# A change to a kernel

A Trainium2 kernel in Tile for eight cores. Each change is traced through the code before it is run; then its result is given, and at the end why.

## The inputs

From the reference program:

~~~python
D_MODEL = 1024
BATCH = 1
SEQ = 512
DEPTH = 1
LRU_WIDTH = 1024
LRU_HEADS = 16
LRU_HEAD_DIM = LRU_WIDTH // LRU_HEADS
LRU_CONV = 4
LRU_C = 8.0
HYENA_WIDTH = 1024
HYENA_ORDER = 2
HYENA_CONV = 3
FILTER_EMB = 33
FILTER_BANDS = (FILTER_EMB - 1) // 2
FILTER_HIDDEN = 64
DECAY_FAST = 0.3
DECAY_SLOW = 1.5
DECAY_TARGET = 1e-2
N_BRANCHES = 2
IN_COLS = 2 * LRU_WIDTH + (HYENA_ORDER + 1) * HYENA_WIDTH + N_BRANCHES * D_MODEL
N_EXPERTS = 16
CAPACITY_FACTOR = 2
D_FF_EXPERT = 2 * D_MODEL
EPS = 1e-6
kernel_name = "hybrid_rglru_hyena_ecmoe_encoder"
~~~

The reference program's inputs, by name, type and shape, before any split over the cores:

~~~text
x: bfloat16 [1, 512, 1024]
g_mix: bfloat16 [1, 1024]
w_in: bfloat16 [1, 1024, 7168]
conv_a_w: bfloat16 [1, 4, 1024]
conv_a_b: bfloat16 [1, 1024]
lru_w_r: bfloat16 [1, 2, 16, 64, 64]
lru_b_r: bfloat16 [1, 2, 1024]
lru_w_i: bfloat16 [1, 2, 16, 64, 64]
lru_b_i: bfloat16 [1, 2, 1024]
lru_lambda: bfloat16 [1, 2, 1024]
w_a_out: bfloat16 [1, 1024, 1024]
conv_b_w: bfloat16 [1, 3, 3072]
conv_b_b: bfloat16 [1, 3072]
filt_w1: bfloat16 [1, 33, 64]
filt_b1: bfloat16 [1, 64]
filt_w2: bfloat16 [1, 64, 64]
filt_b2: bfloat16 [1, 64]
filt_w3: bfloat16 [1, 64, 4096]
filt_freq: bfloat16 [1, 2, 64]
filt_bias: bfloat16 [1, 2, 1024]
w_b_out: bfloat16 [1, 1024, 1024]
w_o: bfloat16 [1, 1024, 1024]
g_ffn: bfloat16 [1, 1024]
w_router: bfloat16 [1, 1024, 16]
w_gate: bfloat16 [1, 16, 1024, 2048]
w_up: bfloat16 [1, 16, 1024, 2048]
w_down: bfloat16 [1, 16, 2048, 1024]
g_final: bfloat16 [1024]
~~~

## The kernel

This version passes the check below. Parts that the changes do not touch are left out, as marked.

~~~python
import math
import ml_dtypes
import numpy as np
import concourse.bass as bass
from concourse import mybir
ALL = ("core_a", "core_b", "hbm")
BF = mybir.dt.bfloat16
FH = mybir.dt.float16
F32 = mybir.dt.float32
ACT = mybir.ActivationFunctionType
ALU = mybir.AluOpType
AX = mybir.AxisListType
EPS = 1e-6
SQ = 8.0
CONTIG = "R (a b) f -> S (R a) b f"
GROUPS = [list(range(8))]
XS = 64.0
DEPTH = 3
def input_shard_spec():
    return {
        "conv_a_w": (None, None, ALL),
        "conv_a_b": (None, ALL),
# ... lines 23 to 28 left out
        "w_a_out": (None, None, ALL),
        "w_b_out": (None, None, ALL),
        "w_o": (None, None, ALL),
        "w_gate": (None, ALL, None, None),
        "w_up": (None, ALL, None, None),
        "w_down": (None, ALL, None, None),
    }
def _consts():
    n = np.arange(512)
    ph = 2.0 * np.pi * (((2 * n[:, None] + 1) * (2 * n[None, :] + 1)) % 4096) / 4096.0
    dft = np.cos(ph).reshape(4, 128, 512).transpose(1, 0, 2).reshape(128, 2048).astype(np.float16)
    ident = np.eye(128).astype(np.float16)
    identb = np.eye(128).astype(ml_dtypes.bfloat16)
    tri = (np.arange(128)[:, None] < np.arange(128)[None, :]).astype(np.float16)
    al = (np.pi * (2 * n + 1) / 2048.0).reshape(4, 128).T
    t = n.reshape(4, 128).T
    sgn = np.where(np.arange(128) % 2 == 0, 1.0, -1.0)[:, None]
    cf = np.concatenate(
        [np.cos(al) / 32.0, np.sin(al) / 32.0, -np.sin(al) / 32.0, -t / 511.0, sgn], 1
    ).astype(np.float32)
    cf2 = np.concatenate([np.eye(128), np.tile(np.arange(64)[None, :], (128, 1))], 1).astype(np.float32)
    tt = np.linspace(0.0, 1.0, 512)
    w = 2.0 * math.pi / 512 * n
    f = np.linspace(1e-4, 15, 16)
    z = np.concatenate([tt[:, None], np.cos(w[:, None] * f), -np.sin(w[:, None] * f)], 1)
    z = np.ascontiguousarray(np.concatenate([z, np.ones((512, 1))], 1).T).astype(np.float32)
    dl = np.abs(np.linspace(math.log(1e-2) / 1.5, math.log(1e-2) / 0.3, 1024)).astype(np.float32)
    eye = (np.eye(512) * XS).astype(np.float16)
    dcy = np.concatenate([-tt[:, None] * dl[None, :], -(tt + 1.0 / 511)[:, None] * dl[None, :]], 0)
    dcy = np.exp(dcy).reshape(2, 4, 128, 8, 128).transpose(3, 2, 0, 1, 4).reshape(1024, 1024).astype(np.float16)
    return dict(
        dec=dcy, dft=dft, ident=ident, identb=identb, tri=tri, cf=cf, cf2=cf2, z=z, eye=eye
    )
def kernel(tc, ins, outs):
    nc = tc.nc
    out = outs[0]
    cd = {k: nc.inline_tensor(a, name=f"cst_{k}") for k, a in _consts().items()}
    pid = nc.sync.partition_id()
    pidv = nc.vector.partition_id()
    with (
        tc.sbuf_pool(name="big", bufs=1) as bigp,
        tc.sbuf_pool(name="cst", bufs=1) as cp,
        tc.psum_pool(name="ps", bufs=8) as pp,
    ):
        def ps(shape=(128, 512), dt=F32):
            return pp.tile(list(shape), dt, name="ps")
        def big(kb, shape, dt, name):
            return bigp.tile(list(shape), dt, name=name, offset=int(kb * 1024))
        def sm(shape, dt, name):
            return cp.tile(list(shape), dt, name=name)
        S, A, P = nc.sync, nc.scalar, nc.gpsimd
        V, T = nc.vector, nc.tensor
        ET = mybir.EngineType
        with tc.manual_schedule(engines={ET.PE, ET.Activation, ET.DVE, ET.Pool, ET.SP}):
            x_sb = big(0, [128, 4, 1024], BF, "x_sb")
            xv = ins["x"][0].rearrange("(t p) d -> p t d", p=128)
            ident = sm([128, 128], FH, "ident")
            identb = sm([128, 128], BF, "identb")
            zt = big(30, [34, 512], F32, "zt")
            w1b = sm([34, 64], BF, "w1b")
            w2b = sm([65, 64], BF, "w2b")
            fqb = sm([65, 2, 64], BF, "fqb")
            prA = sm([16, 128], BF, "prA")
            prB = sm([32, 128], BF, "prB")
            cf = sm([128, 17], F32, "cf")
            pre = sm([128, 1], F32, "pre")
            zero = sm([128, 512], FH, "zero")
            tri = sm([128, 128], FH, "tri")
            iota = sm([128, 64], FH, "iota")
            cf2 = sm([128, 192], F32, "cf2")
            gfin = sm([64, 1024], BF, "gfin")
            nhalf = sm([128, 4], F32, "nhalf")
            V.memset(pre[:], 0.0)
            V.memset(zero[:], 0.0)
            V.memset(prA[:], 0.0)
            V.memset(prB[:], 0.0)
            w_in = big(16, [128, 7, 8, 128], BF, "w_in")
            wv = ins["w_in"][0].rearrange("(k p) (g c) -> p k g c", p=128, c=1024)
            def load_win(g):
                S.dma_start(out=w_in[:, g], in_=wv[:, :, g, bass.ds(pid * 128, 128)])
            own = lambda ap3: ap3[:, :, bass.ds(pid * 128, 128)]
            def warm(n):
                d = ps()
                for _ in range(n):
                    T.matmul(d[:], zero[:, 0:128], zero[:], start=True, stop=True)
            h1 = big(40, [65, 512], F32, "h1")
            h2 = big(42, [64, 513], FH, "h2")
            lwc = sm([128, 2, 2, 64], BF, "lwc")
            fb = sm([1, 256], BF, "fb")
            for t in range(4):
                S.dma_start(out=x_sb[:, t, :], in_=xv[:, t, :])
            A.dma_start(out=zt[:], in_=cd["z"][:, :])
            A.dma_start(out=w2b[0:64, :], in_=ins["filt_w2"][0])
            nc.scalar.activation(pre[:], pre[:], ACT.Sin)
            P.dma_start(out=fqb[:], in_=ins["filt_freq"][0:1].broadcast_to([65, 2, 64]))
            P.dma_start(out=w1b[0:33, :], in_=ins["filt_w1"][0])
            P.dma_start(out=w1b[33:34, :], in_=ins["filt_b1"][:, :])
            P.dma_start(out=w2b[64:65, :], in_=ins["filt_b2"][:, :])
            P.dma_start(out=ident[:], in_=cd["ident"][:, :])
            P.dma_start(out=prA[0:8, :], in_=ins["g_mix"][0].rearrange("(k p) -> k p", k=8))
            P.memset(nhalf[:], -0.5)
            P.memset(h1[64:65, :], 1.0)
            P.dma_start(out=prA[8:10, :], in_=ins["lru_lambda"][0])
            P.dma_start(out=cf[:], in_=cd["cf"][:, :])
            P.memset(h2[:, 512:513], 0.0)
            S.dma_start(
                out=prB[9:18, :],
                in_=ins["conv_b_w"][0].rearrange("k (g c) -> (k g) c", c=1024)[:, bass.ds(pid * 128, 128)],
            )
            S.dma_start(
                out=prB[18:21, :],
                in_=ins["conv_b_b"][0].rearrange("(g c) -> g c", g=3)[:, bass.ds(pid * 128, 128)],
            )
            load_win(2)
            S.dma_start(out=prB[0:4, :], in_=ins["conv_a_w"][0])
            S.dma_start(out=prB[4:5, :], in_=ins["conv_a_b"][:, :])
            S.dma_start(out=prB[5:7, :], in_=ins["lru_b_r"][0])
            S.dma_start(out=prB[7:9, :], in_=ins["lru_b_i"][0])
            load_win(0)
            w3b = sm([64, 4, 128], BF, "w3b")
            S.dma_start(out=w3b[:], in_=own(ins["filt_w3"][0].rearrange("h (q c) -> h q c", q=4)))
            dec = big(44, [128, 2, 4, 128], FH, "dec")
            S.dma_start(out=dec[:].rearrange("p d t c -> p (d t c)"), in_=cd["dec"][bass.ds(pid * 128, 128), :])
            dft = big(32, [128, 2, 4, 512], FH, "dft")
            S.dma_start(out=dft[:, 0].rearrange("p b c -> p (b c)"), in_=cd["dft"][:, :])
            for g in (3, 4, 1, 5, 6):
                load_win(g)
            wa = sm([128, 8, 128], BF, "wa")
            wb = sm([128, 8, 128], BF, "wb")
            wo = sm([128, 8, 128], BF, "wo")
            wr = sm([128, 16], BF, "wr")
            sel = sm([128, 4, 64], FH, "sel")
            for tl, nm in ((wb, "w_b_out"), (wa, "w_a_out"), (wo, "w_o")):
                S.dma_start(out=tl[:], in_=ins[nm][0].rearrange("(p k) c -> p k c", p=128))
            S.dma_start(out=wr[:], in_=ins["w_router"][0, bass.ds(pid * 128, 128), :])
            S.dma_start(
                out=sel[:], in_=cd["eye"][:, :].rearrange("(t p) c -> p t c", p=128)[:, :, bass.ds(pid * 64, 64)]
            )
            MAGIC = 12582912.0
            w1 = sm([34, 64], F32, "w1")
            w2 = sm([65, 64], F32, "w2")
            mu = [big(88, [64, 512], F32, "mu"), big(88, [64, 512], F32, "mu")]
            mv = [big(90, [64, 512], F32, "mv"), big(90, [64, 512], F32, "mv")]
            def reduce_arg(l, mps):
                V.tensor_scalar(mv[l][:], mps[:], MAGIC, MAGIC, op0=ALU.add, op1=ALU.subtract)
                V.tensor_tensor(mu[l][:], mps[:], mv[l][:], op=ALU.subtract)
            warm(9)
            V.scalar_tensor_tensor(w1[:], w1b[:], 1.0 / (2.0 * math.pi), fqb[0:34, 0], op0=ALU.mult, op1=ALU.mult)
            mp0 = ps((64, 512))
            T.matmul(mp0[:], w1[:], zt[:], start=True, stop=True)
            xnT = big(8, [128, 8, 512], FH, "xnT")
            ss = sm([128, 4], F32, "ss")
            rs = sm([128, 4], F32, "rs")
            xn = big(56, [128, 4, 1024], FH, "xn")
            jks = [big(64 + 2 * t, [128, 1024], BF, "jk") for t in range(4)]
            for t in range(3):
                nc.scalar.activation(jks[t][:], x_sb[:, t, :], ACT.Square, accum_out=ss[:, t : t + 1])
            pca = sm([128, 16], F32, "pca")
            warm(9)
            V.scalar_tensor_tensor(
                jks[3][:], x_sb[:, 3, :], 1.0, x_sb[:, 3, :], op0=ALU.mult, op1=ALU.mult, accum_out=ss[:, 3:4]
            )
            V.tensor_scalar(rs[:], ss[:], 1.0 / 1024, EPS, op0=ALU.mult, op1=ALU.add)
            P.tensor_tensor(rs[:], rs[:], nhalf[:], op=ALU.pow)
            for gi, nm in enumerate(("lru_w_r", "lru_w_i")):
                P.dma_start(out=lwc[:, gi], in_=ins[nm][0].rearrange("d h i j -> (h i) d j"))
            P.dma_start(out=fb[:], in_=ins["filt_bias"][0].rearrange("(a n) c -> a (n c)", a=1))
            V.tensor_copy(identb[:], ident[:])
            p_ps = ps((128, 16), BF)
            T.transpose(p_ps[:], prA[:], identb[0:16, 0:16])
            reduce_arg(0, mp0)
            V.scalar_tensor_tensor(w2[:], w2b[:], 1.0 / (2.0 * math.pi), fqb[:, 1], op0=ALU.mult, op1=ALU.mult)
            nc.scalar.activation(h1[0:64, :], mu[0][:], ACT.Sin, scale=6.283185)
            V.tensor_copy(pca[:], p_ps[:])
            tps = [ps((128, 2, 512), FH) for _ in range(4)]
            mp1 = ps((64, 512))
            for t in range(4):
                V.tensor_scalar(xn[:, t, :], x_sb[:, t, :], rs[:, t : t + 1], None, op0=ALU.mult)
                for k in range(8):
                    T.transpose(
                        tps[k // 2][:, k % 2, t * 128 : t * 128 + 128], xn[:, t, k * 128 : k * 128 + 128], ident[:]
                    )
                if t == 1:
                    T.matmul(mp1[:], w2[:], h1[:], start=True, stop=True)
            pc = sm([128, 32], F32, "pc")
            pb_ps = ps((128, 32), BF)
            T.transpose(pb_ps[:], prB[:], identb[0:32, 0:32])
            for k in range(8):
                if k in (2, 5, 7):
                    nc.scalar.activation(xnT[:, k, :], tps[k // 2][:, k % 2], ACT.Copy, scale=pca[:, k : k + 1])
                else:
                    V.tensor_scalar(xnT[:, k, :], tps[k // 2][:, k % 2], pca[:, k : k + 1], None, op0=ALU.mult)
                if k == 1:
# ... lines 222 to 245 left out
            def proj(g):
                p = ps()
                for k in range(8):
                    T.matmul(p[:], w_in[:, g, k, :], xnT[:, k, :], start=(k == 0), stop=(k == 7))
                return p
            def convb_mm(i):
                p = ps()
                for k in range(3):
                    T.matmul(p[:], dg[:, 4 + 3 * k + i, :], hyp[:, i, k : k + 512], start=(k == 0), stop=(k == 2))
                return p
            def convb_out(i, p, dst):
                if i == 0:
                    nc.scalar.activation(dst, p[:], ACT.Identity, bias=pc[:, 18:19])
                else:
                    nc.scalar.activation(dst, p[:], ACT.Identity, bias=cb16[:, i : i + 1], scale=1.0 / 16)
            w3v = w3b[:].rearrange("h (n d) c -> h d n c", n=2)
            pq = big(48, [128, 2, 4, 256], FH, "pq")
            def fmm(t):
                fps = ps()
                fv = fps[:].rearrange("p (d n c) -> p d n c", d=2, n=2)
                for d in range(2):
                    T.matmul(fv[:, d], h2[:, t * 128 + d : t * 128 + d + 128], w3v[:, d], start=True, stop=True)
                return fv
            def fdve(t, fv):
                hd = big(52 + 2 * (t % 2), [128, 2, 2, 128], FH, "hd")
                V.tensor_tensor(hd[:], fv, dec[:, :, t, None, :].broadcast_to([128, 2, 2, 128]), op=ALU.mult)
                hdf = hd[:].rearrange("p d n c -> p d (n c)")
                if t == 0:
                    V.tensor_tensor(hdf[0:1, 0], hdf[0:1, 0], fb[:], op=ALU.add)
                V.tensor_tensor(pq[:, 0, t, :], hdf[:, 0], hdf[:, 1], op=ALU.add)
                V.tensor_tensor(pq[:, 1, t, :], hdf[:, 1], hdf[:, 0], op=ALU.subtract)
            def s_half(t):
                V.tensor_scalar(dft[:, 1, t, :], dft[:, 0, t, ::-1], cf[:, 16:17], None, op0=ALU.mult)
# ... lines 279 to 312 left out
            def spec(f):
                kp = ps()
                for a in range(2):
                    for t in range(4):
                        T.matmul(
                            kp[:, a * 256 : a * 256 + 256],
                            dft[:, a, t, f * 128 : f * 128 + 128],
                            pq[:, a, t, :],
                            start=(t == 0),
                            stop=(t == 3),
                        )
                return kp
            def rot(f, kp):
                k1 = big(92 + 2 * (f % 2), [128, 512], F32, "k1")
                nc.scalar.activation(k1[:, 0:256], kp[:, 0:256], ACT.Copy, scale=cf[:, f : f + 1])
                nc.scalar.activation(k1[:, 256:512], kp[:, 0:256], ACT.Copy, scale=cf[:, 4 + f : 5 + f])
                V.scalar_tensor_tensor(
                    kre[:, f, :], kp[:, 256:512], cf[:, 8 + f : 9 + f], k1[:, 0:256], op0=ALU.mult, op1=ALU.add
                )
                V.scalar_tensor_tensor(
                    kim[:, f, :], kp[:, 256:512], cf[:, f : f + 1], k1[:, 256:512], op0=ALU.mult, op1=ALU.add
                )
            def tr_z(zc):
                tps = ps((128, 512), FH)
                for t in range(4):
                    T.transpose(tps[:, t * 128 : t * 128 + 128], zc[:, t * 128 : t * 128 + 128], ident[:])
                zT = big(85, [128, 512], FH, "zT")
                V.tensor_copy(zT[:], tps[:])
                return zT
            def fwd(hf, zT):
                up_ = ps()
                for a in range(2):
# ... lines 345 to 353 left out
                return up_
            def fwd_out(hf, up_):
                u16 = big(88 + hf, [128, 2, 2, 128], FH, "u16")
                nc.scalar.copy(u16[:].rearrange("p a f c -> p (a f c)"), up_[:])
                return u16
            def spec_mul(n, hf, u16):
                kr = kre[:, None, 2 * hf : 2 * hf + 2, n * 128 : n * 128 + 128].broadcast_to([128, 2, 2, 128])
                ki = kim[:, None, 2 * hf : 2 * hf + 2, n * 128 : n * 128 + 128].broadcast_to([128, 2, 2, 128])
                ta = big(52 + hf, [128, 2, 2, 128], FH, "ta")
                tb = big(54 + hf, [128, 2, 2, 128], FH, "tb")
                y2 = big(90 + hf, [128, 2, 2, 128], FH, "y2")
                V.tensor_tensor(ta[:], u16[:], kr, op=ALU.mult)
                V.tensor_tensor(tb[:], u16[:, ::-1], ki, op=ALU.mult)
                V.tensor_tensor(y2[:, 0], ta[:, 0], tb[:, 0], op=ALU.add)
                V.tensor_tensor(y2[:, 1], ta[:, 1], tb[:, 1], op=ALU.subtract)
                return y2
            def inv(yp, hf, y2):
                for a in range(2):
                    for f in range(2):
                        T.matmul(
                            yp[:],
                            y2[:, a, f, :],
                            dft[:, a, 2 * hf + f, :],
                            start=(hf == 0 and a == 0 and f == 0),
                            stop=(hf == 1 and a == 1 and f == 1),
                        )
# ... lines 380 to 384 left out
            def gate_mm(d, gi):
                gp = ps()
                T.matmul(gp[:], lw[:, d, gi, :], xa[:], start=True, stop=True)
                return gp
            def gate_out(gp, d, gi):
                nc.scalar.activation(
                    (aa, ti)[gi][:, d, :], gp[:], ACT.Tanh, scale=0.5, bias=hb[:, 2 * gi + d : 2 * gi + d + 1]
                )
# ... lines 393 to 420 left out
            for d in range(2):
                nc.scalar.activation(
                    om[:, d, :], aa[:, d, :], ACT.Exp, scale=hs2[:, d : d + 1], bias=hs2[:, d : d + 1]
                )
            V.tensor_scalar(ti[:], ti[:], 1.0, None, op0=ALU.add)
            z1 = big(81, [128, 512], FH, "z1")
            V.tensor_tensor(z1[:], yp[:], gx[:, 0, :], op=ALU.mult)
            pp4 = proj(4)
            zT = tr_z(z1)
            V.tensor_tensor(ti[:], ti[:], xa[:, None, :].broadcast_to([128, 2, 512]), op=ALU.mult)
            for d in range(2):
                nc.scalar.activation(
                    aa[:, d, :], aa[:, d, :], ACT.Exp, scale=hs[:, d : d + 1], bias=hs[:, d : d + 1]
                )
            V.tensor_scalar(om[:], om[:], 1.0, None, op0=ALU.min)
            u0 = fwd(0, zT)
            u1 = fwd(1, zT)
            nc.scalar.copy(hyp[:, 2, 1:513], pp4[:])
            nc.scalar.activation(om16[:], om[:], ACT.Sqrt, scale=-0.25 / 256, bias=quart[:])
            V.memset(om16[:, 0, 0:1], 0.5 / 16)
            V.memset(om16[:, 1, 511:512], 0.5 / 16)
# ... lines 442 to 445 left out
            V.tensor_tensor(ti[:], ti[:], om16[:], op=ALU.mult)
            V.tensor_tensor_scan(hsc[:, 0, :], aa[:, 0, :], ti[:, 0, :], 0.0, op0=ALU.mult, op1=ALU.add)
            y2a = spec_mul(1, 0, u16a)
            y2b = spec_mul(1, 1, u16b)
            convb_out(2, p, gx[:, 1, :])
            nc.scalar.activation(gel[:], pp1[:], ACT.Gelu_apprx_tanh)
            V.tensor_tensor_scan(
                hsc[:, 1, ::-1], aa[:, 1, ::-1], ti[:, 1, ::-1], 0.0, op0=ALU.mult, op1=ALU.add
            )
            pp5 = proj(5)
# ... lines 456 to 458 left out
            ua = big(83, [128, 512], FH, "ua")
            V.tensor_tensor(ua[:], hsc[:, 0, :], hsc[:, 1, :], op=ALU.add)
            V.tensor_tensor(ua[:], ua[:], gel[:], op=ALU.mult)
            ub = big(82, [128, 512], FH, "ub")
            ub_done = V.scalar_tensor_tensor(
                ub[:], yp[:], 1.0 / XS, gx[:, 1, :], op0=ALU.mult, op1=ALU.mult
            )
            nc.scalar.activation(gab[:, 0, :], pp5[:], ACT.Tanh, scale=0.5)
            pp6 = proj(6)
            nc.scalar.activation(gab[:, 1, :], pp6[:], ACT.Tanh, scale=0.5)
            V.tensor_scalar(gab[:], gab[:], 0.5, 0.5, op0=ALU.mult, op1=ALU.add)
            xo = sm([128, 4, 128], FH, "xo")
            xoT = sm([128, 512], FH, "xoT")
            V.tensor_scalar(xo[:], x_sb[:, :, bass.ds(pidv * 128, 128)], 1.0 / XS, None, op0=ALU.mult)
            tps = ps((128, 512), FH)
            for t in range(4):
                T.transpose(tps[:, t * 128 : t * 128 + 128], xo[:, t, :], ident[:])
            nc.scalar.copy(xoT[:], tps[:])
            P.dma_start(out=tri[:], in_=cd["tri"][:, :])
            P.dma_start(out=cf2[:], in_=cd["cf2"][:, :])
            P.dma_start(out=gfin[:], in_=ins["g_final"][None, :].broadcast_to([64, 1024]))
            V.tensor_copy(iota[:], cf2[:, 128:192])
            prC = sm([8, 128], BF, "prC")
            P.dma_start(out=prC[:], in_=ins["g_ffn"][0].rearrange("(k p) -> k p", k=8))
            pg = sm([128, 8], F32, "pg")
            p_ps = ps((128, 8), BF)
            T.transpose(p_ps[:], prC[:], identb[0:8, 0:8])
            V.tensor_copy(pg[:], p_ps[:])
            wrf = sm([128, 16], F32, "wrf")
            V.tensor_scalar(wrf[:], wr[:], pg[:, bass.ds(pidv, 1)], None, op0=ALU.mult)
        def allgather_at(cc, sem, dst, src, pat="R p f -> S p R f"):
            sizes = {"b": 8} if "b" in pat else None
            return cc.remote_dma_broadcast_einops(dst, src, remote_sem=sem, repeat=pat, sizes=sizes)
        def allgather(dst, src, pat="R p f -> S p R f"):
            with tc.collective(replica_groups=GROUPS, shared_outs=[dst], sems=1) as cc:
                inc = allgather_at(cc, cc.sems[0], dst, src, pat)
                cc.wait_inc(cc.sems[0], inc, acquire=[dst])
        uaall = big(19 * 8, [128, 8, 512], FH, "uaall")
        uball = big(20 * 8, [128, 8, 512], FH, "uball")
        keys = []
        for e in range(2):
            for j in range(4):
                keys += [("g", e, j), ("u", e, j)]
        for q in range(2):
            keys += [("d", 0, 0, q), ("d", 1, 0, q)]
        for pc_ in (1, 2):
            keys += [("d", 0, pc_), ("d", 1, pc_)]
        blocks = list(range(12, 19)) + [5, 4, 6, 7, 8, 2, 0, 19, 20, 1] + [12, 13, 14, 15, 5, 4, 6]
        chunks = {}
        inflight = []
        def dep(d, on, why):
            tc.add_manual_dep(
                d.ins,
                on.ins.name,
                mybir.DependencyInfo(mybir.DependencyClass.Sync, mybir.DependencyReason.DATA),
                reason=why,
            )
        def load_h(n, after=None):
            for _ in range(n):
                i, hf = divmod(len(inflight), 2)
                key = keys[i]
                e = key[1]
                wide = key[0] == "d" and key[2] > 0
                if hf == 0:
                    chunks[key] = big(8 * blocks[i], [128, 16, 256] if wide else [128, 8, 512], BF, "wch")
                w = chunks[key]
                if wide:
                    col = 256 + 256 * key[2]
                    src = ins["w_down"][0, e].rearrange("(j p) d -> p j d", p=128)[:, :, col : col + 256]
                elif key[0] == "d":
                    q = key[3]
                    src = ins["w_down"][0, e].rearrange("(j p) d -> p j d", p=128)[:, 8 * q : 8 * q + 8, 0:512]
                else:
                    nm = "w_gate" if key[0] == "g" else "w_up"
                    src = ins[nm][0, e].rearrange("(k p) f -> p k f", p=128)[:, :, key[2] * 512 : key[2] * 512 + 512]
                m = 8 if wide else 4
                d = S.dma_start(out=w[:, m * hf : m * hf + m], in_=src[:, m * hf : m * hf + m])
                if after is not None:
                    dep(d, after, "keep the queues free for an exchange")
                if len(inflight) >= DEPTH:
                    dep(d, inflight[-DEPTH], "bound the weights in flight")
                inflight.append(d)
        load_h(15)
        with tc.collective(replica_groups=GROUPS, shared_outs=[uaall[:], uball[:]], sems=2) as cc:
            inc_a = allgather_at(cc, cc.sems[0], uaall[:], ua[:], CONTIG)
            inc_b = allgather_at(cc, cc.sems[1], uball[:], ub[:], CONTIG)
            cc.wait_inc(cc.sems[0], inc_a, acquire=[uaall[:]])
            cc.wait_inc(cc.sems[1], inc_b, acquire=[uball[:]])
        load_h(4, ub_done)
        mg = big(87, [128, 512], FH, "mg")
        def mix(w, g):
            yps = ps()
            for k in range(8):
                T.matmul(yps[:], w[:, k, :], g[:, k, :], start=(k == 0), stop=(k == 7))
            return yps
        def warm_on(src, n):
            d = ps()
            for _ in range(n):
                T.matmul(d[:], src[:, 0:128], src[:], start=True, stop=True)
        m1 = big(88, [128, 512], F32, "t1")
        m2 = big(90, [128, 512], F32, "t2")
        ya = mix(wa, uaall)
        V.scalar_tensor_tensor(m1[:], ya[:], 16.0 / XS, gab[:, 0, :], op0=ALU.mult, op1=ALU.mult)
        warm_on(ub, 1)
        yb = mix(wb, uball)
        V.tensor_tensor(m2[:], yb[:], gab[:, 1, :], op=ALU.mult)
        mg_done = V.tensor_tensor(mg[:], m1[:], m2[:], op=ALU.add)
        mgall = big(8, [128, 8, 512], FH, "mgall")
        allgather(mgall[:], mg[:], CONTIG)
        load_h(4, mg_done)
        warm_on(mg, 12)
# ... lines 570 to 574 left out
        x1s = big(84, [128, 512], FH, "x1s")
        with tc.manual_schedule(engines={ET.PE}):
            xT = ps()
            for k in range(8):
                T.matmul(xT[:], wo[:, k, :], mgall[:, k, :], start=(k == 0), stop=False)
            T.matmul(xT[:], ident[:], xoT[:], start=False, stop=True)
            V.tensor_copy(x1T[:], xT[:])
            nc.scalar.activation(sqT[:], xT[:], ACT.Square, scale=SQ)
            xs = ps()
            lp = ps((128, 68))
            for t in range(4):
                o = xs[:, t * 128 : t * 128 + 128]
                for k in range(8):
                    T.matmul(o, mgall[:, k, t * 128 : t * 128 + 128], wo[:, k, :], start=(k == 0), stop=False)
                T.matmul(o, ident[:], xo[:, t, :], start=False, stop=True)
                if t == 0:
                    for q in range(4):
# ... lines 592 to 602 left out
        x1all = big(24, [128, 8, 512], FH, "x1all")
        with tc.collective(replica_groups=GROUPS, shared_outs=[lgall[:], x1all[:]], sems=2) as cc:
            inc_a = allgather_at(cc, cc.sems[0], lgall[:], lg[:])
            inc_b = allgather_at(cc, cc.sems[1], x1all[:], x1s[:])
            cc.wait_inc(cc.sems[0], inc_a, acquire=[lgall[:]])
            cc.wait_inc(cc.sems[1], inc_b, acquire=[x1all[:]])
        load_h(11, lg_done)
        warm_on(x1s, 6)
        L = sm([128, 4, 17], F32, "L")
# ... lines 612 to 644 left out
        for e in range(2):
            for j in range(4):
# ... lines 647 to 655 left out
                )
            V.tensor_tensor(eq[:, e], eq[:, e], tri[:, None, :].broadcast_to([128, 4, 128]), op=ALU.add)
            V.tensor_scalar(eq[:, e], eq[:, e], 0.0, None, op0=ALU.is_gt)
        for e in range(2):
            for t in range(4):
                o = cps[:, t * 2 + e : t * 2 + e + 1]
                others = [j for j in range(4) if j != t]
                for j in others:
                    T.matmul(
                        o, gt[:, e, j, t * 128 : t * 128 + 128], onesh[:], start=(j == others[0]), stop=False
                    )
                T.matmul(o, eq[:, e, t, :], onesh[:], start=False, stop=True)
            if e == 0:
                warm_on(x1s, 7)
# ... lines 670 to 679 left out
        xe = big(76, [128, 8, 128], FH, "xe")
        for hf in range(2):
            g = ps()
            for r4 in range(4):
                r = hf * 4 + r4
                for t in range(4):
                    nc.tensor.matmul(
                        g[:, r4 * 128 : r4 * 128 + 128],
                        x1all[:, r, t * 128 : t * 128 + 128],
                        oh[:, t, :],
                        start=(t == 0),
                        stop=(t == 3),
                    )
            nc.vector.tensor_tensor(
                xe[:, hf * 4 : hf * 4 + 4, :],
                g[:].rearrange("p (r c) -> p r c", r=4),
                pg[:, 4 * hf : 4 * hf + 4, None].broadcast_to([128, 4, 128]),
                op=ALU.mult,
            )
        for t in range(4):
            for e in range(2):
                V.tensor_scalar(
                    ohv[:, t, e, :], iota[:], cnt[:, t, e : e + 1], af[:, t, e : e + 1],
                    op0=ALU.is_equal, op1=ALU.mult,
                )
        tps = ps((128, 512), FH)
        for t in range(4):
            T.transpose(tps[:, t * 128 : t * 128 + 128], ohv[:, t].rearrange("p e c -> p (e c)"), ident[:])
        pT = sm([128, 512], FH, "pT")
        nc.scalar.copy(pT[:], tps[:])
        pall = sm([128, 8, 64], FH, "pall")
        with tc.collective(replica_groups=GROUPS, shared_outs=[pall[:]], sems=1) as cc:
            inc = cc.remote_dma_broadcast_einops(
                pall[:], pT[:], remote_sem=cc.sems[0], rearrange="R p (S f) -> S p R f", sizes={"f": 64}
            )
            cc.wait_inc(cc.sems[0], inc, acquire=[pall[:]])
        load_h(14)
        hT = big(72, [128, 2, 16, 64], BF, "hT")
        for e in range(2):
            for j in range(4):
                gps, ups = ps((128, 256)), ps((128, 256))
                for kind, pt in (("g", gps), ("u", ups)):
                    w = chunks[(kind, e, j)]
                    for f in range(4):
                        for k in range(8):
                            nc.tensor.matmul(
                                pt[:, f * 64 : f * 64 + 64],
                                w[:, k, f * 128 : f * 128 + 128],
                                xe[:, k, e * 64 : e * 64 + 64],
                                start=(k == 0),
                                stop=(k == 7),
                            )
                sg = big(92 + j % 2, [128, 256], F32, "sg")
                nc.scalar.activation(sg[:], gps[:], ACT.Silu)
                nc.vector.tensor_tensor(
                    hT[:, e, 4 * j : 4 * j + 4, :].rearrange("p f c -> p (f c)"), sg[:], ups[:], op=ALU.mult
                )
        ye = big(78, [128, 1024], BF, "ye")
        pieces = [(0, 512), (512, 256), (768, 256)]
        yeall = [big(16 * 8 + c0 / 64, [128, 8, cw], BF, "yeall%d" % c0) for c0, cw in pieces]
        fo = []
        for c0, cw in pieces:
            f = ps((64, cw))
            for t in range(4):
                T.matmul(
                    f[:], sel[:, t, :], x1all[:, c0 // 128 : (c0 + cw) // 128, t * 128 : t * 128 + 128],
                    start=(t == 0), stop=False,
                )
            fo.append(f)
        fs = sm([64, 3], F32, "fs")
        fr = sm([64, 1], F32, "fr")
        fg = big(72, [64, 512], F32, "fg")
        yo = sm([64, 1024], BF, "yo")
        dm = ps()
        def filler(n):
            for _ in range(n):
                T.matmul(dm[:], zero[:, 0:128], zero[:], start=True, stop=True)
        def combine(i):
            c0, cw = pieces[i]
            for r in range(8):
                T.matmul(fo[i][:], pall[:, r, :], yeall[i][:, r, :], start=False, stop=(r == 7))
            jk = big(80 + i, [64, cw], BF, "jk3")
            nc.scalar.activation(jk[:], fo[i][:], ACT.Square, accum_out=fs[:, i : i + 1])
        with tc.manual_schedule(engines={ET.PE}):
            for i, (c0, cw) in enumerate(pieces):
                yps = ps((128, cw))
                if i == 0:
                    for q in range(2):
                        for jj in range(8):
                            for e in range(2):
                                T.matmul(
                                    yps[e * 64 : e * 64 + 64, :],
                                    hT[:, e, 8 * q + jj, :],
                                    chunks[("d", e, 0, q)][:, jj, :],
                                    start=(q == 0 and jj == 0),
                                    stop=(q == 1 and jj == 7),
                                )
                else:
                    for jj in range(16):
                        for e in range(2):
                            T.matmul(
                                yps[e * 64 : e * 64 + 64, :],
                                hT[:, e, jj, :],
                                chunks[("d", e, i)][:, jj, :],
                                start=(jj == 0),
                                stop=(jj == 15),
                            )
                    filler(1)
                if cw == 512:
                    V.tensor_copy(ye[:, c0 : c0 + cw], yps[:])
                else:
                    nc.scalar.copy(ye[:, c0 : c0 + cw], yps[:])
            with tc.collective(replica_groups=GROUPS, shared_outs=[y[:] for y in yeall], sems=3) as cc:
                incs = [
                    allgather_at(cc, cc.sems[i], yeall[i][:], ye[:, c0 : c0 + cw]) for i, (c0, cw) in enumerate(pieces)
                ]
                for i in range(3):
                    cc.wait_inc(cc.sems[i], incs[i], acquire=[yeall[i][:]])
            combine(0)
            combine(1)
            filler(3)
            combine(2)
        V.tensor_tensor(fg[:], fo[0][:], gfin[:, 0:512], op=ALU.mult)
        V.scalar_tensor_tensor(fr[:], fs[:, 0:1], EPS * 1024, fs[:, 1:2], op0=ALU.add, op1=ALU.add)
        V.tensor_scalar(fr[:], fr[:], fs[:, 2:3], 1.0 / 1024, op0=ALU.add, op1=ALU.mult)
        P.tensor_tensor(fr[:], fr[:], nhalf[0:64, 0:1], op=ALU.pow)
        nc.scalar.activation(yo[:, 0:512], fg[:], ACT.Copy, scale=fr[:, 0:1])
        for i in (1, 2):
            c0, cw = pieces[i]
            V.scalar_tensor_tensor(
                yo[:, c0 : c0 + cw], fo[i][:], fr[:, 0:1], gfin[:, c0 : c0 + cw], op0=ALU.mult, op1=ALU.mult
            )
        yoall = big(18 * 8, [64, 8, 1024], BF, "yoall")
        allgather(yoall[:], yo[:])
        S.dma_start(out=out[0].rearrange("(r p) d -> p r d", p=64), in_=yoall[:])
~~~

## The check

Each version is built for the chip and then run in the instruction-level simulator with its race detector on. The run must end, and the outputs must be finite and agree with the reference within bounds. A version can fail by a data race, a semaphore race, a deadlock, NaN or inf, wrong values, a read of memory that it has not written, or a refusal by the build. The simulator fills memory that was never written with NaN and refuses most reads of bytes that still belong to an earlier tile. Tile gives a tile its slot at its first write; tiles of one tag take their slots in the order in which the code first writes them, while other ready work may be reordered; a deadlock over slots is found when the kernel is built. The race detector takes semaphore waits and drains, with what follows from them, as order. Queue order serves between TensorE's matmuls and transposes, except in the row-tile case below; on another engine it does not order a compute instruction's write after an earlier compute instruction's read, whatever the distance. It also counts as data races, when nothing orders them, two engines on one PSUM bank and 32-partition quadrant, reads included; two matmuls from different row tiles of one tiling mode into one bank and quadrant; and two Pool instructions in which different Q7 cores both read or both write the same 16 partitions, the cores being counted from each operand's start partition. A wait on an engine's compute instruction covers its earlier compute instructions. Most reads of SBUF or PSUM bytes last written under another tensor's name are refused, padding included.

## Change 1, to the kernel above

~~~diff
--- before.py
+++ after.py
@@ -38,6 +38,7 @@
     ph = 2.0 * np.pi * (((2 * n[:, None] + 1) * (2 * n[None, :] + 1)) % 4096) / 4096.0
     dft = np.cos(ph).reshape(4, 128, 512).transpose(1, 0, 2).reshape(128, 2048).astype(np.float16)
     ident = np.eye(128).astype(np.float16)
+    identx = (np.eye(128) * XS).astype(np.float16)
     identb = np.eye(128).astype(ml_dtypes.bfloat16)
     tri = (np.arange(128)[:, None] < np.arange(128)[None, :]).astype(np.float16)
     al = (np.pi * (2 * n + 1) / 2048.0).reshape(4, 128).T
@@ -53,11 +54,10 @@
     z = np.concatenate([tt[:, None], np.cos(w[:, None] * f), -np.sin(w[:, None] * f)], 1)
     z = np.ascontiguousarray(np.concatenate([z, np.ones((512, 1))], 1).T).astype(np.float32)
     dl = np.abs(np.linspace(math.log(1e-2) / 1.5, math.log(1e-2) / 0.3, 1024)).astype(np.float32)
-    eye = (np.eye(512) * XS).astype(np.float16)
     dcy = np.concatenate([-tt[:, None] * dl[None, :], -(tt + 1.0 / 511)[:, None] * dl[None, :]], 0)
     dcy = np.exp(dcy).reshape(2, 4, 128, 8, 128).transpose(3, 2, 0, 1, 4).reshape(1024, 1024).astype(np.float16)
     return dict(
-        dec=dcy, dft=dft, ident=ident, identb=identb, tri=tri, cf=cf, cf2=cf2, z=z, eye=eye
+        dec=dcy, dft=dft, ident=ident, identb=identb, tri=tri, cf=cf, cf2=cf2, z=z, identx=identx
     )
 def kernel(tc, ins, outs):
     nc = tc.nc
@@ -94,9 +94,10 @@
             pre = sm([128, 1], F32, "pre")
             zero = sm([128, 512], FH, "zero")
             tri = sm([128, 128], FH, "tri")
+            identx = sm([128, 128], FH, "identx")
             iota = sm([128, 64], FH, "iota")
             cf2 = sm([128, 192], F32, "cf2")
-            gfin = sm([64, 1024], BF, "gfin")
+            gfin = sm([128, 2, 64], BF, "gfin")
             nhalf = sm([128, 4], F32, "nhalf")
             V.memset(pre[:], 0.0)
             V.memset(zero[:], 0.0)
@@ -157,12 +158,14 @@
             wb = sm([128, 8, 128], BF, "wb")
             wo = sm([128, 8, 128], BF, "wo")
             wr = sm([128, 16], BF, "wr")
-            sel = sm([128, 4, 64], FH, "sel")
             for tl, nm in ((wb, "w_b_out"), (wa, "w_a_out"), (wo, "w_o")):
                 S.dma_start(out=tl[:], in_=ins[nm][0].rearrange("(p k) c -> p k c", p=128))
             S.dma_start(out=wr[:], in_=ins["w_router"][0, bass.ds(pid * 128, 128), :])
             S.dma_start(
-                out=sel[:], in_=cd["eye"][:, :].rearrange("(t p) c -> p t c", p=128)[:, :, bass.ds(pid * 64, 64)]
+                out=gfin[:],
+                in_=ins["g_final"].rearrange("(h d) -> h d", h=2)[None, :, bass.ds(pid * 64, 64)].broadcast_to(
+                    [128, 2, 64]
+                ),
             )
             MAGIC = 12582912.0
             w1 = sm([34, 64], F32, "w1")
@@ -475,8 +478,8 @@
                 T.transpose(tps[:, t * 128 : t * 128 + 128], xo[:, t, :], ident[:])
             nc.scalar.copy(xoT[:], tps[:])
             P.dma_start(out=tri[:], in_=cd["tri"][:, :])
+            P.dma_start(out=identx[:], in_=cd["identx"][:, :])
             P.dma_start(out=cf2[:], in_=cd["cf2"][:, :])
-            P.dma_start(out=gfin[:], in_=ins["g_final"][None, :].broadcast_to([64, 1024]))
             V.tensor_copy(iota[:], cf2[:, 128:192])
             prC = sm([8, 128], BF, "prC")
             P.dma_start(out=prC[:], in_=ins["g_ffn"][0].rearrange("(k p) -> k p", k=8))
@@ -499,10 +502,9 @@
         for e in range(2):
             for j in range(4):
                 keys += [("g", e, j), ("u", e, j)]
-        for q in range(2):
-            keys += [("d", 0, 0, q), ("d", 1, 0, q)]
-        for pc_ in (1, 2):
-            keys += [("d", 0, pc_), ("d", 1, pc_)]
+        for h in range(2):
+            for q in range(2):
+                keys += [("d", 0, h, q), ("d", 1, h, q)]
         blocks = list(range(12, 19)) + [5, 4, 6, 7, 8, 2, 0, 19, 20, 1] + [12, 13, 14, 15, 5, 4, 6]
         chunks = {}
         inflight = []
@@ -518,21 +520,17 @@
                 i, hf = divmod(len(inflight), 2)
                 key = keys[i]
                 e = key[1]
-                wide = key[0] == "d" and key[2] > 0
                 if hf == 0:
-                    chunks[key] = big(8 * blocks[i], [128, 16, 256] if wide else [128, 8, 512], BF, "wch")
+                    chunks[key] = big(8 * blocks[i], [128, 8, 512], BF, "wch")
                 w = chunks[key]
-                if wide:
-                    col = 256 + 256 * key[2]
-                    src = ins["w_down"][0, e].rearrange("(j p) d -> p j d", p=128)[:, :, col : col + 256]
-                elif key[0] == "d":
-                    q = key[3]
-                    src = ins["w_down"][0, e].rearrange("(j p) d -> p j d", p=128)[:, 8 * q : 8 * q + 8, 0:512]
+                if key[0] == "d":
+                    h, q = key[2:]
+                    src = ins["w_down"][0, e].rearrange("(j p) d -> p j d", p=128)
+                    src = src[:, 8 * q : 8 * q + 8, 512 * h : 512 * h + 512]
                 else:
                     nm = "w_gate" if key[0] == "g" else "w_up"
                     src = ins[nm][0, e].rearrange("(k p) f -> p k f", p=128)[:, :, key[2] * 512 : key[2] * 512 + 512]
-                m = 8 if wide else 4
-                d = S.dma_start(out=w[:, m * hf : m * hf + m], in_=src[:, m * hf : m * hf + m])
+                d = S.dma_start(out=w[:, 4 * hf : 4 * hf + 4], in_=src[:, 4 * hf : 4 * hf + 4])
                 if after is not None:
                     dep(d, after, "keep the queues free for an exchange")
                 if len(inflight) >= DEPTH:
@@ -707,12 +705,14 @@
             T.transpose(tps[:, t * 128 : t * 128 + 128], ohv[:, t].rearrange("p e c -> p (e c)"), ident[:])
         pT = sm([128, 512], FH, "pT")
         nc.scalar.copy(pT[:], tps[:])
-        pall = sm([128, 8, 64], FH, "pall")
-        with tc.collective(replica_groups=GROUPS, shared_outs=[pall[:]], sems=1) as cc:
-            inc = cc.remote_dma_broadcast_einops(
-                pall[:], pT[:], remote_sem=cc.sems[0], rearrange="R p (S f) -> S p R f", sizes={"f": 64}
-            )
-            cc.wait_inc(cc.sems[0], inc, acquire=[pall[:]])
+        xr = sm([128, 2, 4, 64], FH, "xr")
+        xb = x1all[:].rearrange("p r (t b c) -> p r b t c", t=4, b=2)
+        for h in range(2):
+            V.tensor_copy(
+                xr[:, h], xb[:, bass.ds(4 * h + ((pidv & 6) >> 1), 1), bass.ds(pidv & 1, 1)].rearrange("p r b t c -> p (r b t) c")
+            )
+        pall = big(24, [128, 8, 512], FH, "pall")
+        allgather(pall[:], pT[:])
         load_h(14)
         hT = big(72, [128, 2, 16, 64], BF, "hT")
         for e in range(2):
@@ -735,80 +735,86 @@
                     hT[:, e, 4 * j : 4 * j + 4, :].rearrange("p f c -> p (f c)"), sg[:], ups[:], op=ALU.mult
                 )
         ye = big(78, [128, 1024], BF, "ye")
-        pieces = [(0, 512), (512, 256), (768, 256)]
-        yeall = [big(16 * 8 + c0 / 64, [128, 8, cw], BF, "yeall%d" % c0) for c0, cw in pieces]
+        yeall = sm([128, 2, 8, 64], BF, "yeall")
+        yo = sm([128, 528], FH, "yo")
+        st = yo[:, 512:528].bitcast(F32).rearrange("p (h t) -> p h t", h=2)
+        yoall = big(56, [128, 8, 528], FH, "yoall")
+        yout = big(80, [128, 4, 1024], BF, "yout")
         fo = []
-        for c0, cw in pieces:
-            f = ps((64, cw))
-            for t in range(4):
-                T.matmul(
-                    f[:], sel[:, t, :], x1all[:, c0 // 128 : (c0 + cw) // 128, t * 128 : t * 128 + 128],
-                    start=(t == 0), stop=False,
-                )
+        for h in range(2):
+            f = ps((128, 256))
+            T.matmul(f[:], identx[:], xr[:, h].rearrange("p t c -> p (t c)"), start=True, stop=False)
             fo.append(f)
-        fs = sm([64, 3], F32, "fs")
-        fr = sm([64, 1], F32, "fr")
-        fg = big(72, [64, 512], F32, "fg")
-        yo = sm([64, 1024], BF, "yo")
         dm = ps()
         def filler(n):
             for _ in range(n):
                 T.matmul(dm[:], zero[:, 0:128], zero[:], start=True, stop=True)
-        def combine(i):
-            c0, cw = pieces[i]
-            for r in range(8):
-                T.matmul(fo[i][:], pall[:, r, :], yeall[i][:, r, :], start=False, stop=(r == 7))
-            jk = big(80 + i, [64, cw], BF, "jk3")
-            nc.scalar.activation(jk[:], fo[i][:], ACT.Square, accum_out=fs[:, i : i + 1])
+        def down(h):
+            yps = ps()
+            for q in range(2):
+                for jj in range(8):
+                    for e in range(2):
+                        T.matmul(
+                            yps[e * 64 : e * 64 + 64, :],
+                            hT[:, e, 8 * q + jj, :],
+                            chunks[("d", e, h, q)][:, jj, :],
+                            start=(q == 0 and jj == 0),
+                            stop=(q == 1 and jj == 7),
+                        )
+            V.tensor_copy(ye[:, 512 * h : 512 * h + 256], yps[:, 0:256])
+            nc.scalar.copy(ye[:, 512 * h + 256 : 512 * h + 512], yps[:, 256:512])
+        def combine(h):
+            f = fo[h]
+            for t in range(4):
+                for r in range(8):
+                    T.matmul(
+                        f[:, t * 64 : t * 64 + 64], pall[:, r, t * 128 : t * 128 + 128], yeall[:, h, r, :],
+                        start=False, stop=(t == 3 and r == 7),
+                    )
+            sq = big(88 + h, [128, 256], FH, "sq")
+            nc.scalar.activation(sq[:], f[:], ACT.Square, scale=1.0 / XS)
+            V.scalar_tensor_tensor(
+                yo[:, 256 * h : 256 * h + 256].rearrange("p (t c) -> p t c", t=4),
+                f[:].rearrange("p (t c) -> p t c", t=4),
+                1.0 / XS,
+                gfin[:, h, None, :].broadcast_to([128, 4, 64]),
+                op0=ALU.mult,
+                op1=ALU.mult,
+            )
+            V.tensor_reduce(st[:, h], sq[:].rearrange("p (t c) -> p t c", t=4), axis=AX.X, op=ALU.add)
         with tc.manual_schedule(engines={ET.PE}):
-            for i, (c0, cw) in enumerate(pieces):
-                yps = ps((128, cw))
-                if i == 0:
-                    for q in range(2):
-                        for jj in range(8):
-                            for e in range(2):
-                                T.matmul(
-                                    yps[e * 64 : e * 64 + 64, :],
-                                    hT[:, e, 8 * q + jj, :],
-                                    chunks[("d", e, 0, q)][:, jj, :],
-                                    start=(q == 0 and jj == 0),
-                                    stop=(q == 1 and jj == 7),
-                                )
-                else:
-                    for jj in range(16):
-                        for e in range(2):
-                            T.matmul(
-                                yps[e * 64 : e * 64 + 64, :],
-                                hT[:, e, jj, :],
-                                chunks[("d", e, i)][:, jj, :],
-                                start=(jj == 0),
-                                stop=(jj == 15),
-                            )
-                    filler(1)
-                if cw == 512:
-                    V.tensor_copy(ye[:, c0 : c0 + cw], yps[:])
-                else:
-                    nc.scalar.copy(ye[:, c0 : c0 + cw], yps[:])
-            with tc.collective(replica_groups=GROUPS, shared_outs=[y[:] for y in yeall], sems=3) as cc:
+            down(0)
+            down(1)
+            with tc.collective(replica_groups=GROUPS, shared_outs=[yeall[:]], sems=2) as cc:
                 incs = [
-                    allgather_at(cc, cc.sems[i], yeall[i][:], ye[:, c0 : c0 + cw]) for i, (c0, cw) in enumerate(pieces)
+                    cc.remote_dma_broadcast_einops(
+                        yeall[:, h], ye[:, 512 * h : 512 * h + 512], remote_sem=cc.sems[h],
+                        rearrange="R p (S f) -> S p R f", sizes={"f": 64},
+                    )
+                    for h in range(2)
                 ]
-                for i in range(3):
-                    cc.wait_inc(cc.sems[i], incs[i], acquire=[yeall[i][:]])
+                for h in range(2):
+                    cc.wait_inc(cc.sems[h], incs[h], acquire=[yeall[:, h]])
+            filler(2)
             combine(0)
+            filler(4)
             combine(1)
-            filler(3)
-            combine(2)
-        V.tensor_tensor(fg[:], fo[0][:], gfin[:, 0:512], op=ALU.mult)
-        V.scalar_tensor_tensor(fr[:], fs[:, 0:1], EPS * 1024, fs[:, 1:2], op0=ALU.add, op1=ALU.add)
-        V.tensor_scalar(fr[:], fr[:], fs[:, 2:3], 1.0 / 1024, op0=ALU.add, op1=ALU.mult)
-        P.tensor_tensor(fr[:], fr[:], nhalf[0:64, 0:1], op=ALU.pow)
-        nc.scalar.activation(yo[:, 0:512], fg[:], ACT.Copy, scale=fr[:, 0:1])
-        for i in (1, 2):
-            c0, cw = pieces[i]
-            V.scalar_tensor_tensor(
-                yo[:, c0 : c0 + cw], fo[i][:], fr[:, 0:1], gfin[:, c0 : c0 + cw], op0=ALU.mult, op1=ALU.mult
-            )
-        yoall = big(18 * 8, [64, 8, 1024], BF, "yoall")
         allgather(yoall[:], yo[:])
-        S.dma_start(out=out[0].rearrange("(r p) d -> p r d", p=64), in_=yoall[:])
+        fr = sm([128, 4], F32, "fr")
+        V.tensor_reduce(
+            fr[:],
+            yoall[:, :, 512:528].bitcast(F32).rearrange("p r (h t) -> p t r h", h=2),
+            axis=AX.XY,
+            op=ALU.add,
+        )
+        V.tensor_scalar(fr[:], fr[:], 1.0 / 1024, EPS / (XS * XS), op0=ALU.mult, op1=ALU.add)
+        P.tensor_tensor(fr[:], fr[:], nhalf[:], op=ALU.pow)
+        for t in range(4):
+            V.tensor_scalar(
+                yout[:, t].rearrange("p (h r c) -> p r h c", h=2, r=8),
+                yoall[:, :, 0:512].rearrange("p r (h t c) -> p r h t c", h=2, t=4)[:, :, :, t],
+                fr[:, t : t + 1],
+                None,
+                op0=ALU.mult,
+            )
+            (S, A)[t % 2].dma_start(out=out[0].rearrange("(t p) d -> p t d", p=128)[:, t], in_=yout[:, t])
~~~

### Trace

1. Hunks in order.
   - `_consts`: adds `identx` = 64·I (fp16), drops `eye`.
   - Tiles: `identx` [128,128]; `gfin` becomes [128,2,64]; `sel` goes.
   - SP queue: the `sel` load is replaced by a broadcast load of `gfin` with a `pid` slice.
   - Pool queue: `identx` load in, old `gfin` load out.
   - `keys`/`load_h`: every down weight is now a [128,8,512] chunk keyed ("d", e, h, q), 4 rows per half.
   - `xr` (two DVE copies with `pidv` offsets); `pall` moves to 24 KiB as [128,8,512] with a plain allgather.
   - Tail: `yeall`, `yo`, `st`, `yoall` (56 KiB), `yout` (80 KiB), two `fo` banks, `down`, `combine`, a 2-semaphore collective.
   - End: a gather of `yo` with its statistics, `fr`, `yout`, four stores on SP and ACT.

2. Weight keys. 16 gate/up keys plus 2·2·2 = 8 down keys make 24, so 48 halves; 15+4+4+11+14 = 48. `blocks` has 7+10+7 = 24 entries. Index 16 is ("d",0,0,0) in block 1; index 17 is ("d",1,0,0) in block 12; index 23 is ("d",1,1,1) in block 6. Each chunk is 8·512·2 = 8 KiB, one block. For q=1, h=1 the source is rows 8:16, columns 512:1024, and `down` reads `chunks[("d", e, h, q)][:, jj, :]` against `hT[:, e, 8 * q + jj, :]`. Agrees. The removed `wide` branch carried no wait; both `dep` calls stay.

3. Does `xr` take the right columns? `x1all[p, r, t*128+d]` is token t·128+p, model column r·128+d, as the old `sel` matmul used it. The sender's pattern `"R p (S f) -> S p R f"` with f=64 gives core S columns 512h+64S to +64. That is r = 4h+S//2 and b = S%2. For S=5, h=1: r = 4+((5&6)>>1) = 6, b = 1, column 6·128+64 = 832 = 512+320. For S=7: r = 7, in bounds. The slice [p,1,1,4,64] merges to [p,4,64], only unit dimensions joining t; this matches `xr[:, h]`.

4. `pall` lies on the bytes of `x1all` (24 to 32 KiB, both 8 KiB). Can a peer's write land while `x1all` is still read? Its later printed readers are the `xe` matmuls and the two `xr` copies, all before the gather; the old late readers through `sel` are gone. The destination is named in `shared_outs=[dst]`, and collectives have ready signals that peers wait for, so a new tile there is announced only after the old tile's accessors release it. `x1s` and `pT` are other tiles. Nothing after names `x1all`. That closes the overwrite.

5. Combine shapes. `pT` has rows (e,c) and columns t·128+token, and `pall[:, r, t * 128 : ...]` is [K=128, M=128 tokens]. `yeall[:, h, r, :]` is [128,64], so each matmul fills `f[:, t*64:+64]`. The first matmul, `identx` by `xr`, writes all 256 columns with `start=True`, setting every bit; the 32 later ones add with `start=False`. Scale: `xr` holds x/64, times 64 gives x, as `sel` did.

6. Is the missing `stop` for t=0..2 a fault? Only t=3, r=7 sets it. The Trainium skill's PSUM page states that `last_mm` has no observable effect on hardware, so on a chip sums for the other columns are complete and readable. Tile's wait orders the readers after the matmuls into that bank.

7. PSUM sharing. `f` is read by ScalarE (`Square`) and VectorE; `yps` by VectorE (0:256) and ScalarE (256:512). Each pair touches one bank and would collide unordered, but Tile serializes two engines on one bank of a tensor. The fillers write `dm`, its own bank. Live tiles: two `fo`, two `yps`, `dm`: five of eight, leaving three for the last `gps`/`ups`, which release through `Silu` and the multiply. No cycle. The e=0 and e=1 outputs use partitions 0 and 64: column tiles, with full-height rows.

8. Statistics. `yo[:, 512:528]` is 16 fp16 = 8 fp32, viewed [128,2,4], starting at byte 1024, aligned. `sq` is (x/64)² in fp16: for x≈1 about 2.4e-4; small entries go subnormal but matter little to a sum. `tensor_reduce` writes fp32, so accumulation is not low precision. All 528 columns are written before the gather: 0:256 and 256:512 by the two combines, 512:520 and 520:528 by the reductions.

9. Could fp32 halves read as fp16 raise a NaN? The gather moves bytes with equal dtypes, and the only reader of those columns is `yoall[:, :, 512:528].bitcast(F32)`. No arithmetic sees the halves as fp16. The row step 528 halves to 264 evenly.

10. Final scale. `"p r (h t) -> p t r h"` reduced over XY sums 8 cores × 2 halves × 64 columns = 1024. `fr` = (mean/64² + EPS/64²)^-0.5 = 64/rms, and `yo` is x·g/64, giving x·g/rms. `gfin` column is 512h+64·pid+c, matching step 3. `fr` and `nhalf` are both [128,4].

11. Output map. `yout[:, t]` as p r h c addresses h·512+r·64+c; the source picks 256h+64t+c of core r. Both are [128,8,2,64]. The store goes to token t·128+p. Four stores cover four disjoint 128-row groups.

12. Space and overlaps. `yoall` is 8·528·2 = 8448 bytes: 56 to 64.25 KiB, blocks 7 and 8, holding ("g",1,1) and ("u",1,1), whose readers end in the expert loop. Down chunks sit in blocks 1, 12–15, 5, 4, 6; none overlaps. `yout` 80–88, `sq` at 88 and 89, `ye` 78–80, `hT` 72–76 are disjoint. Small-pool change: +256 −1792 −512 −1024 +2048 −992 +1024, and `fs`/`fr` are tiny: it shrinks.

13. Two-semaphore collective: does either half read early? `cc.wait_inc(cc.sems[h], incs[h], acquire=[yeall[:, h]])` pairs each half with its own semaphore, so completions of one cannot meet the other's wait. `ye` halves are sent after their DVE and ScalarE writers by Tile's dependencies.

14. Operands: Pool touches only SBUF (`fr`, `nhalf`); each DVE instruction has at most one PSUM input. `identx` is loaded once on the Pool queue before use and `gfin` on SP; both are written under their own names. Lines placing other middle tiles are left out, but those tiles belong to earlier phases.

15. Weighing: no printed line fails. The riskiest new access is the remote write of `pall` over `x1all`, closed by `shared_outs=[dst]` with the last `x1all` reads at the `xr` copies. Residual doubt lies with the builder's acceptance of the `pidv` expressions and of the bitcast views. The forecast is that the version should pass.

Verdict before the run: it passes the check (chance of passing: 79 in 100).

### Result

The version produced NaN or inf.

~~~text
concourse.bass_interp.WorkerFailure: Worker process crashed during simulation: 2 (exit code 1), 4 (exit code 1), 5 (exit code 1), 7 (exit code 1)
Worker 2 raised bass_rust.NonfiniteError: yo_1644 has 27 nan elements, 0.039950284090909095%
(The other workers' errors are in this exception's `raised`, and on stderr.)
~~~

## Trying a fix

Worker 2 reports 27 NaN elements in `yo_1644`, 0.03995%: that makes 67584 elements, exactly 128·528, so `yo` was inspected as fp16. Its columns 512:528 hold eight fp32 sums per partition, written through `st`. The low half of an fp32 is arbitrary mantissa bits; about one in 32 has fp16's five exponent bits all set, about 32 NaNs expected among 1024 sums. Step 9 dismissed this wrongly: `allgather(yoall[:], yo[:])` itself reads the halves as fp16. The change's fp16 declaration of `yo` set it off. A repair needs a type finite for both contents. Pairs of finite fp16 values are finite as fp32, because an all-ones fp32 exponent needs the upper fp16's exponent all ones. Declaring `yo` and `yoall` F32 keeps full precision; fp16 views serve only the value columns. No other printed gather mixes types.

~~~diff
--- before.py
+++ after.py
@@ -737,7 +737,8 @@
         ye = big(78, [128, 1024], BF, "ye")
         yeall = sm([128, 2, 8, 64], BF, "yeall")
-        yo = sm([128, 528], FH, "yo")
-        st = yo[:, 512:528].bitcast(F32).rearrange("p (h t) -> p h t", h=2)
-        yoall = big(56, [128, 8, 528], FH, "yoall")
+        yo = sm([128, 264], F32, "yo")
+        yh = yo[:, 0:256].bitcast(FH)
+        st = yo[:, 256:264].rearrange("p (h t) -> p h t", h=2)
+        yoall = big(56, [128, 8, 264], F32, "yoall")
         yout = big(80, [128, 4, 1024], BF, "yout")
         fo = []
@@ -775,5 +776,5 @@
             nc.scalar.activation(sq[:], f[:], ACT.Square, scale=1.0 / XS)
             V.scalar_tensor_tensor(
-                yo[:, 256 * h : 256 * h + 256].rearrange("p (t c) -> p t c", t=4),
+                yh[:, 256 * h : 256 * h + 256].rearrange("p (t c) -> p t c", t=4),
                 f[:].rearrange("p (t c) -> p t c", t=4),
                 1.0 / XS,
@@ -804,5 +805,5 @@
         V.tensor_reduce(
             fr[:],
-            yoall[:, :, 512:528].bitcast(F32).rearrange("p r (h t) -> p t r h", h=2),
+            yoall[:, :, 256:264].rearrange("p r (h t) -> p t r h", h=2),
             axis=AX.XY,
             op=ALU.add,
@@ -813,5 +814,5 @@
             V.tensor_scalar(
                 yout[:, t].rearrange("p (h r c) -> p r h c", h=2, r=8),
-                yoall[:, :, 0:512].rearrange("p r (h t c) -> p r h t c", h=2, t=4)[:, :, :, t],
+                yoall[:, :, 0:256].bitcast(FH).rearrange("p r (h t c) -> p r h t c", h=2, t=4)[:, :, :, t],
                 fr[:, t : t + 1],
                 None,
~~~

The gather now reads 264 fp32 values per partition, all finite whenever the fp16 values and sums are. Sizes stay: 1056 bytes per row of `yo`, 8448 for `yoall`, same offsets, so no overlap changes. The 256 fp32 columns give 512 fp16 columns and 8 sums follow. The new risk is the narrowing bitcast of a sliced view, where the failing version only widened; a numerical fault in the unseen final steps could also surface. A pass is likely. Chance of passing: 85 in 100.

The patched version passed the check.

The pass confirms that fp32-declared tiles end the refusal. It does not show which access objected, nor that fp16 sums would fail, so "A repair needs a type finite for both contents" is too strong. "No other printed gather mixes types" cannot cover `lg`, whose writers are left out. The patch only quiets the check: bytes, sizes and order stay the same. It gives up nothing; the patched version was not run on a chip.

## Why change 1 failed

The rule is the check's own: NaN or inf fails a version, here in the tile `yo`, which is not itself an output, and an fp16 count over a tile takes every half as a value, whatever view wrote it. Before the change `fs` kept the statistics in an F32 tile of its own, and `yo` held only BF values. On a chip the gather copies bytes between equal dtypes and the sums are read as fp32, so only the checker objects.

The trace in hindsight. Step 9 asked the right question and closed it with "No arithmetic sees the halves as fp16." It assumed that only arithmetic could object. The check's text lists NaN or inf among the failures without limiting it to arithmetic. The step names the gather as a mover of bytes, but does not ask what its source `yo[:]`, taken whole, holds in the tile's own dtype.

The test needed was on bit patterns: what does the low half of an fp32 sum look like under `yo = sm([128, 528], FH, "yo")`? With so many sums per core, at least one bad pattern was nearly certain on ordinary inputs.

Step 8 stopped at alignment and accumulation precision of the same columns. Step 15's "no printed line fails" rests on step 9 and falls with it; its doubt was whether the builder accepts the `pidv` expressions and the bitcast views, not the values under those views. The patched version keeps both kinds of expression and passes. The counts in steps 2, 3, 10 and 11 hold.

To carry over. When a change packs fp32 values into an fp16 tile through `bitcast`, check what their low halves look like in fp16 wherever the whole tile is sent, since this simulator can judge finiteness in that dtype. Declaring the tile F32 and viewing finite fp16 data through it cannot create a nonfinite fp32 pattern.
